# A change to a kernel

A Trainium2 kernel in raw Bass. Each change is traced through the code before it is run; then its result is given, and at the end why.

## The inputs

From the reference program:

~~~python
D_MODEL = 2048
BATCH = 1
SEQ = 512
DEPTH = 1
DEC_BATCH = 8
DEC_SEQ = 8
PAST_LEN = 2048
PAGE_SIZE = 128
ATT_HEADS = 16
ATT_HEAD_DIM = 64
D_ATT = ATT_HEADS * ATT_HEAD_DIM
Q_BLOCK = 128
D_SSM = D_MODEL
SSM_HEAD_DIM = 64
SSM_HEADS = D_SSM // SSM_HEAD_DIM
SSM_GROUPS = 8
SSM_STATE = 128
CONV_WIDTH = 4
CONV_DIM = D_SSM + 2 * SSM_GROUPS * SSM_STATE
SSD_CHUNK = 128
PEER_HEADS = 8
N_KEYS = 128
N_EXPERTS = N_KEYS * N_KEYS
PK_DIM = 256
PK_HALF = PK_DIM // 2
PK_TOPK = 16
PEER_BLOCK = 128
IN_SIZES = (D_ATT, D_ATT, D_ATT, ATT_HEADS, D_SSM, CONV_DIM, SSM_HEADS, D_MODEL, D_MODEL)
N_IN = 3 * D_ATT + ATT_HEADS + D_SSM + CONV_DIM + SSM_HEADS + 2 * D_MODEL
DEEPNORM_ALPHA = (2 * DEPTH) ** 0.25
DEEPNORM_BETA = (8 * DEPTH) ** -0.25
NORM_EPS = 1e-5
CACHE_FORGET_BIAS = 7.0
kernel_name = 'fox_mamba2_peer_hybrid_step'
~~~

The reference program's inputs, by name, type and shape:

~~~text
x_prompt: float32 [1, 512, 2048]
x_sample: float32 [8, 8, 2048]
cache_k: float32 [1, 160, 128, 16, 64]
cache_v: float32 [1, 160, 128, 16, 64]
cache_logf: float32 [1, 160, 128, 16]
state_ssm: float32 [1, 8, 32, 64, 128]
state_conv: float32 [1, 8, 3, 4096]
page_table: int32 [8, 16]
w_in: float32 [1, 2048, 13360]
b_fgate: float32 [1, 16]
conv_w: float32 [1, 4, 4096]
conv_b: float32 [1, 4096]
dt_bias: float32 [1, 32]
a_log: float32 [1, 32]
d_skip: float32 [1, 32]
ssm_norm_w: float32 [1, 2048]
w_br_att: float32 [1, 1024, 2048]
w_br_ssm: float32 [1, 2048, 2048]
w_out: float32 [1, 2048, 2048]
ln1_g: float32 [1, 2048]
ln1_b: float32 [1, 2048]
w_query: float32 [1, 2048, 2048]
sub_keys: float32 [1, 8, 2, 128, 128]
expert_u: float32 [1, 16384, 2048]
expert_v: float32 [1, 16384, 2048]
ln2_g: float32 [1, 2048]
ln2_b: float32 [1, 2048]
~~~

## The kernel

This version passes the check below. Parts that the changes do not touch are left out, as marked.

~~~python
from contextlib import ExitStack
import concourse.bass as bass
from concourse import mybir
F32 = mybir.dt.float32
F32R = mybir.dt.float32r
I32 = mybir.dt.int32
U32 = mybir.dt.uint32
ALU = mybir.AluOpType
ACT = mybir.ActivationFunctionType
AX = mybir.AxisListType.X
ds = bass.ds
P = 128
D = 2048
KT = D // P
TP, NB, TB = 512, 8, 8
TS = NB * TB
T = TP + TS
HALF = T // 2
AH, DH = 16, 64
# ... lines 20 to 22 left out
PH, NK, TOPK = 8, 128, 16
PICKS = PH * TOPK
# ... lines 25 to 31 left out
class Tools:
# ... lines 33 to 37 left out
    def sem(self, name):
        self.sems.append(self.ctx.enter_context(self.nc.semaphore(name)))
        return self.sems[-1]
# ... lines 41 to 48 left out
    def close(self):
        with self.nc.Block() as block:
            @block.gpsimd
            def _(pool):
# ... lines 53 to 64 left out
        sb = lambda n, s, d=F32: ctx.enter_context(nc.sbuf_tensor(n, s, d))
# ... lines 66 to 76 left out
def project_and_prompt(nc, tl, io, dr, early):
# ... lines 78 to 92 left out
    with ExitStack() as ctx:
        sb = lambda n, s, d=F32: ctx.enter_context(nc.sbuf_tensor(n, s, d))
        xh = sb("a_xh", [P, KT, T], F32R)
        xl = sb("a_xl", [P, KT, T], F32R)
# ... lines 97 to 103 left out
        xh_out = tl.sem("a_xh_out")
        xl_out = tl.sem("a_xl_out")
# ... lines 106 to 181 left out
        uh = dr["uT"].rearrange("a (h p) n -> (a h) p n", p=DH)
# ... lines 183 to 191 left out
        with nc.Block() as block:
            @block.sync
            def _(sp):
                sp.dma_start(w[:, 0, :], io["w_in"][0].rearrange("p k n -> p (k n)")).then_inc(w_in[0], 16)
                for q in range(4):
                    sp.dma_start(stage[q], io["xT"][:, 4 * q:4 * q + 4, :].rearrange("p k n -> p (k n)")).then_inc(x_in[q], 16)
                def load_v(i):
                    it = 1 + i
                    b, q = divmod(i, VB)
                    if it >= RING:
                        sp.wait_ge(w_split, it - RING + 1)
                    sp.dma_start(w[:, it % RING, :], io["w_v"][b, :, 4 * q:4 * q + 4, :].rearrange("p k n -> p (k n)")
                                 ).then_inc(w_in[it % RING], 16)
# ... lines 205 to 209 left out
                sp.wait_ge(xl_out, 4)
# ... lines 211 to 226 left out
                for tau in range(1, FIRST):
                    load_tile(tau)
                    sp.dma_start(gate_rows[(tau - 1) * P:tau * P, :], io["zeros"].to_broadcast([P, D])).then_inc(zeroed, 16)
# ... lines 230 to 243 left out
            def _(pe):
                def product(tau, it, slot, wslot):
# ... lines 246 to 249 left out
                    for k in range(KT):
                        if type(tau) is int and tau == 0 and k % 4 == 0:
                            pe.wait_ge(xl_out, k // 4 + 1)
# ... lines 253 to 330 left out
            def _(act):
                def split_x(q):
                    act.wait_ge(x_in[q], 16)
                    nc.scalar.copy(quarter(xh, q), stage[q]).then_inc(xh_out, 1)
                def split(it):
# ... lines 336 to 338 left out
                    nc.scalar.copy(wh[:, it % 2, :], w[:, it % RING, :]).then_inc(wh_out, 1)
                def split_late(r, t):
# ... lines 341 to 343 left out
                    nc.scalar.copy(wh[:, it % 2, :], w[:, it % RING, :]).then_inc(wh_out, 1)
                def evict(tau):
# ... lines 346 to 348 left out
                    nc.scalar.copy(out[:, tau % RING, 0:HALF], acc[:, 2 * (tau % 2), 0:HALF]).then_inc(copied_a, 1)
                def evict_late(r, t):
# ... lines 351 to 353 left out
                    nc.scalar.copy(out[:, tau % RING, 0:HALF], acc[:, 2 * (tau % 2), 0:HALF]).then_inc(copied_a, 1)
                def v_copy(b):
                    act.wait_ge(item_done, 1 + (b + 1) * VB)
                    for i in range(0, 5, 2):
                        nc.scalar.copy(vout[:, b, i, :], acc[:, (2 + 5 * b + i) % 8, :]).then_inc(v_copied_a, 1)
# ... lines 359 to 382 left out
                def load_head(h, k, r):
                    act.dma_start(qraw[:, k % 2, :], uh[ds(h + 2 * Q0, 1), :, 0:TP].rearrange("a p n -> (a p) n")).then_inc(loaded[k % 2], 16)
                    act.dma_start(ka[0:DH, k % 2, :], uh[ds(h + 2 * K0, 1), :, 0:TP].rearrange("a p n -> (a p) n")).then_inc(loaded[k % 2], 16)
# ... lines 386 to 396 left out
                def copy_turned(r, s):
# ... lines 398 to 402 left out
                    nc.scalar.copy(pT[:, s % 2, 0:b + 1, :], p_t[:, 0:n].rearrange("p (j q) -> p j q", q=P)).then_inc(tc_out, 1)
# ... lines 404 to 454 left out
            def _(dve):
                v = nc.vector
                def split_x(q):
                    dve.wait_ge(xh_out, q + 1)
                    v.tensor_tensor(quarter(xl, q), stage[q], quarter(xh, q), ALU.subtract).then_inc(xl_out, 1)
                def split(it, count):
                    dve.wait_ge(wh_out, count)
                    v.tensor_tensor(wl[:, it % 2, :], w[:, it % RING, :], wh[:, it % 2, :], ALU.subtract).then_inc(w_split, 1)
# ... lines 463 to 631 left out
            def _(pool):
# ... lines 633 to 689 left out
def mamba_and_samples(nc, tl, io, dr, early):
    FACN = 5 * 3 * SR
    GC = 4
    RK, RV = 6, 8
# ... lines 694 to 697 left out
    with ExitStack() as ctx:
        sb = lambda n, s, d=F32: ctx.enter_context(nc.sbuf_tensor(n, s, d))
# ... lines 700 to 773 left out
        v_in = [tl.pool_sem(f"e_v_in{s}") for s in range(RV)]
# ... lines 775 to 793 left out
        with nc.Block() as block:
            @block.sync
            def _(sp):
# ... lines 797 to 816 left out
                def load_v(b):
                    t0 = TP + TB * b
                    sp.dma_start(vn[:, :], dr["v_tok"][t0:t0 + TB, :]).then_inc(v_new_in, 16)
# ... lines 820 to 854 left out
            def _(pool):
# ... lines 856 to 862 left out
                def page_v(b, c):
                    n = PAGES * b + c
                    if n >= RV:
                        pool.wait_ge(v_used, n - RV + 1)
                    pool.indirect_dma_start(vr[:, n % RV, :], None, io["cache_v"],
                                            bass.IndirectOffsetOnAxis(ik[:, n:n + 1], axis=0)).then_inc(v_in[n % RV], 16)
# ... lines 869 to 882 left out
            def _(dve):
# ... lines 884 to 975 left out
                def forget_sums():
# ... lines 977 to 979 left out
                    v.tensor_tensor(rev[:, :], rev[:, :], lf[:, :], ALU.subtract).then_inc(rev_out, 1)
# ... lines 981 to 1057 left out
            def _(act):
# ... lines 1059 to 1076 left out
                for g in range(8):
# ... lines 1078 to 1083 left out
                    for u in range(4):
                        act.wait_ge(t_out, 4 * g + u + 1)
                        nc.scalar.copy(pT[:, 4 * u:4 * u + 4, :], e_ps[:, u, :].rearrange("p (c q) -> p c q", q=P)).then_inc(tc_out, 1)
# ... lines 1087 to 1089 left out
                    nc.scalar.copy(pnT[:, :], e_ps[0:TB, 3, 0:P]).then_inc(tnc_out, 1)
# ... lines 1091 to 1100 left out
            def _(pe):
# ... lines 1102 to 1195 left out
                def values(b, u):
                    pe.wait_ge(tc_out, 4 * b + max(2, u + 1))
                    for c in range(4 * u, 4 * u + 4):
                        m = PAGES * b + c
                        pe.wait_ge(v_in[m % RV], 16 * (m // RV) + 16)
# ... lines 1201 to 1250 left out
def front(nc, tl, io, dr, kept):
    NTL = D // P
    KA = DA // P
    W = KT * P
    RW = 3
    S = 2 * PH
# ... lines 1257 to 1259 left out
    COLS = ((0, 2 * P), (2 * P, T))
    NX1 = COLS[1][1] - COLS[1][0]
    with ExitStack() as ctx:
        place = lambda c, n, s, d=F32: c.enter_context(nc.sbuf_tensor(n, s, d))
        sb = lambda n, s: place(ctx, n, s)
        def over(*named):
            with ExitStack() as c:
                return [place(c, *one) for one in named]
        (_, qt, sk, s1, tv, ti, tf, bv, bi, ba, bf, ex, ef, _, ei, gt, iota, _, xT) = over(
            ("f_skip", [P, 1280]), ("f_qt", [P, S, P]), ("f_sk", [P, S, NK]), ("f_s1", [P, S, NK]),
            ("f_tv", [P, S, TOPK]), ("f_ti", [P, S, TOPK], U32), ("f_tf", [P, S, TOPK]), ("f_bv", [P, PH, TOPK]),
            ("f_bi", [P, PH, TOPK], U32), ("f_ba", [P, PH, TOPK], U32), ("f_bf", [P, 2, PH, TOPK]), ("f_ex", [P, 2, PICKS]),
            ("f_ef", [P, PICKS]), ("f_skip2", [P, 256]), ("f_ei", [P, 5, PICKS], I32), ("f_gt", [P, 5, PICKS]), ("f_iota", [P, TOPK]),
            ("f_skip3", [P, 1176]), ("f_xT", [P, KT, 3 * P]))
        kept.qt, kept.sk, kept.ei, kept.gt, kept.iota, kept.xT = qt, sk, ei, gt, iota, xT
# ... lines 1275 to 1282 left out
        _, x1l = over(("f_rr_below", [P, 5, D]), ("f_x1l", [P, KT, T], F32R))
# ... lines 1284 to 1287 left out
        junkB, x1hB = over(("f_junkB", [P, KT, P]), ("f_x1hB", [P, KT, NX1], F32R))
        mixL = place(ctx, "f_mixL", [P, KT, T], F32R)
        w, = over(("f_w", [P, RW, W]))
        wl = place(ctx, "f_wl", [P, RW, W], F32R)
        wh = place(ctx, "f_wh", [P, 2, W], F32R)
        gate, t2 = over(("f_gate", [P, 4, T]), ("f_t2", [P, T]))
        _, kept.x1 = over(("f_skip4", [P, 680]), ("f_x1", [P, 2, D]))
        gb = sb("f_gb", [P, 2, D])
# ... lines 1296 to 1302 left out
        xh_out = tl.sem("f_xh_out")
        xl_out = tl.sem("f_xl_out")
# ... lines 1305 to 1348 left out
        with nc.Block() as block:
            @block.sync
            def _(sp):
# ... lines 1352 to 1383 left out
                for i in range(RW, ITEMS):
# ... lines 1385 to 1400 left out
                    if Q1 + NTL + 5 <= i < Q1 + NTL + 9:
                        ks = slice(4 * (i - Q1 - NTL - 5), 4 * (i - Q1 - NTL - 5) + 4)
                        sp.dma_start(xT[:, ks, :], dr["x1T"][ks, :, P:4 * P].rearrange("k p n -> p k n")).then_inc(kept_in, 16)
# ... lines 1404 to 1407 left out
                    if i == O1 + 3:
                        sp.wait_ge(mixed, 2 * NTL)
                        for b, name in enumerate(("ln1_g", "ln1_b")):
                            sp.dma_start(gb[:, b, :], io[name].to_broadcast([P, D])).then_inc(gb_in, 16)
            @block.tensor
            def _(pe):
                def three(acc_of, parts, k, first_k, last_k):
                    for t, (stationary, moving) in enumerate(parts):
                        last = nc.tensor.matmul(acc_of, stationary, moving, start=(k == first_k and t == 0), stop=(k == last_k and t == 2))
                    return last
                def merge(step, i, half, ks, hi, lo):
                    if step >= 4:
                        pe.wait_ge(mixed, step - 3)
                    for k in range(ks):
                        if step == 0 and k % 2 == 0:
                            pe.wait_ge(xl_out, k // 2 + 1)
                        if step == NTL and k % 4 == 0:
                            pe.wait_ge(xl_out, 4 + k // 4 + 1)
                        at = half * KA * P + k * P
                        a, b = wh[:, i % 2, at:at + P], wl[:, i % RW, at:at + P]
                        for t, (weights, x) in enumerate(((a, hi), (a, lo), (b, hi))):
# ... lines 1429 to 1442 left out
                def out_piece(i):
# ... lines 1444 to 1451 left out
                    for jj, j in enumerate(GROUPS[g]):
                        n = rows_of(j)
                        for kk in range(4):
                            k = 4 * q + kk
                            hi, lo = mixH[:, k, j * P:j * P + n], mixL[:, k, j * P:j * P + n]
                            a, b = wh[:, i % 2, kk * 512:kk * 512 + 512], wl[:, i % RW, kk * 512:kk * 512 + 512]
                            last = three(acc[0:n, out_bank(g, c, jj), :], ((hi, a), (hi, b), (lo, a)), k, 0, KT - 1)
# ... lines 1459 to 1461 left out
                def query(i):
                    m = i - Q1
                    g = m // NTL
                    lo, hi = COLS[g]
# ... lines 1466 to 1473 left out
                    for k in range(KT):
                        a, b = wh[:, i % 2, k * P:(k + 1) * P], wl[:, i % RW, k * P:(k + 1) * P]
                        xh, xl = x1h[g][:, k, :], x1l[:, k, lo:hi]
                        last = three(acc[:, m % 4, 0:hi - lo], ((a, xh), (a, xl), (b, xh)), k, 0, KT - 1)
# ... lines 1478 to 1488 left out
                for i in range(ITEMS):
# ... lines 1490 to 1493 left out
                    elif i < O1:
                        merge(NTL + i - M2, i, 0, KT, xsh, xsl).then_inc(item_done, 1)
# ... lines 1496 to 1506 left out
            def _(act):
                def split(i):
# ... lines 1509 to 1511 left out
                    for h in range(2):
                        nc.scalar.copy(wh[:, i % 2, h * W // 2:(h + 1) * W // 2], w[:, i % RW, h * W // 2:(h + 1) * W // 2]).then_inc(wh_out, 1)
                def split_xa(q):
                    act.wait_ge(xa_in[q], 16)
                    nc.scalar.copy(xah[:, 2 * q:2 * q + 2, :], xa[:, 2 * q:2 * q + 2, :]).then_inc(xh_out, 1)
                def split_xs(q):
                    act.wait_ge(xs_in[q], 16)
                    nc.scalar.copy(xsh[:, 4 * q:4 * q + 4, :], xs[:, 4 * q:4 * q + 4, :]).then_inc(xh_out, 1)
# ... lines 1520 to 1522 left out
                def mix_hi(n):
                    act.wait_ge(mixed, NTL + n + 1)
                    nc.scalar.copy(mixH[:, n, :], mixT[:, n, :]).then_inc(mixh_out, 1)
# ... lines 1526 to 1541 left out
                def copy_turned(m):
# ... lines 1543 to 1545 left out
                    nc.scalar.copy(x1T[:, 4 * q:4 * q + 4, j * P:j * P + n],
                                   acc[:, 6 + m % 2, :].rearrange("p (a c) -> p a c", c=P)[:, :, 0:n]).then_inc(copied, 1)
                def x1_hi_first(half):
                    act.wait_ge(tok_stored, 32)
                    act.wait_ge(copied, 8)
                    nc.scalar.copy(x1h[0][:, 8 * half:8 * half + 8, :], x1T[:, 8 * half:8 * half + 8, 0:2 * P]).then_inc(x1h_out, 1)
                def x1_hi(j):
                    n = rows_of(j)
                    act.wait_ge(copied, 4 * j + 4)
                    nc.scalar.copy(x1h[1][:, :, (j - 2) * P:(j - 2) * P + n], x1T[:, :, j * P:j * P + n]).then_inc(x1h_out, 1)
                def copy_query(m):
                    lo, hi = COLS[m // NTL]
# ... lines 1558 to 1560 left out
                    if m < NTL:
                        nc.scalar.copy(qt[:, m, :], acc[:, m % 4, 0:P])
                    else:
                        if (m - NTL) % 8 == 0:
                            act.wait_ge(scored, (m - NTL) // 8 + 1)
                        nc.scalar.copy(qt[:, m - NTL, 0:TS], acc[:, m % 4, 2 * P:2 * P + TS])
                    nc.scalar.copy(qo[:, m % 4, 0:hi - lo], acc[:, m % 4, 0:hi - lo])
                    act.drain().then_inc(q_out, 1)
                def copy_scores(half):
                    act.wait_ge(scored, half + 1)
                    nc.scalar.copy(s1[:, 8 * half:8 * half + 8, :].rearrange("p a b -> p (a b)"),
# ... lines 1572 to 1616 left out
            def _(dve):
                v = nc.vector
                halves = lambda x: x.rearrange("p (h c) -> p h c", h=2)
                def split(i):
                    for h in range(2):
                        dve.wait_ge(wh_out, 2 * i + h + 1)
                        part = slice(h * W // 2, (h + 1) * W // 2)
                        last = v.tensor_tensor(wl[:, i % RW, part], w[:, i % RW, part], wh[:, i % 2, part], ALU.subtract)
                    last.then_inc(w_split, 1)
                def split_xa(q):
                    dve.wait_ge(xh_out, q + 1)
                    k = slice(2 * q, 2 * q + 2)
                    v.tensor_tensor(xal[:, k, :], xa[:, k, :], xah[:, k, :], ALU.subtract).then_inc(xl_out, 1)
                def split_xs(q):
                    dve.wait_ge(xh_out, 4 + q + 1)
                    k = slice(4 * q, 4 * q + 4)
                    v.tensor_tensor(xsl[:, k, :], xs[:, k, :], xsh[:, k, :], ALU.subtract).then_inc(xl_out, 1)
# ... lines 1634 to 1645 left out
                def mix_lo(n):
                    dve.wait_ge(mixh_out, n + 1)
                    v.tensor_tensor(mixL[:, n, :], mixT[:, n, :], mixH[:, n, :], ALU.subtract).then_inc(mix_split, 1)
                def add_residual(g, c, i, item):
# ... lines 1650 to 1656 left out
                    part = rr[0:n, j, c * 512:c * 512 + 512]
                    v.scalar_tensor_tensor(part, part, ALPHA, acc[0:n, out_bank(g, c, i), :], ALU.mult, ALU.add,
                                           accum_out=st[0:n, j, c:c + 1]).then_inc(summed, 1)
                def mean(j):
# ... lines 1661 to 1664 left out
                    v.tensor_scalar(st[0:n, j, 5:6], st[0:n, j, 4:5], -1.0 / D, None, ALU.mult).then_inc(mean_out, 1)
                def variance(j):
                    n = rows_of(j)
                    dve.wait_ge(squares, j + 1)
                    v.tensor_scalar(st[0:n, j, 7:8], st[0:n, j, 6:7], 1.0 / D, EPS, ALU.mult, ALU.add).then_inc(var_out, 1)
# ... lines 1670 to 1675 left out
                def weight(j):
                    n = rows_of(j)
                    dve.wait_ge(scaled, j + 1)
                    v.tensor_tensor(rr[0:n, j, :], rr[0:n, j, :], gb[0:n, 0, :], ALU.mult)
                    dve.drain()
                def bias(j):
                    n = rows_of(j)
                    v.tensor_tensor(rr[0:n, j, :], rr[0:n, j, :], gb[0:n, 1, :], ALU.add).then_inc(normed, 1)
                def x1_lo_first(half):
                    k = slice(8 * half, 8 * half + 8)
# ... lines 1686 to 1688 left out
                    v.tensor_tensor(x1l[:, k, 0:2 * P], x1T[:, k, 0:2 * P], x1h[0][:, k, :], ALU.subtract).then_inc(x1_split, 1)
                def x1_lo(j):
# ... lines 1691 to 1693 left out
                    v.tensor_tensor(x1l[:, :, j * P:j * P + n], x1T[:, :, j * P:j * P + n], x1h[1][:, :, (j - 2) * P:(j - 2) * P + n],
                                    ALU.subtract).then_inc(x1_split, 1)
                def top(step, src, lo, hi, vals, idx):
                    for i in range(lo, hi):
# ... lines 1698 to 1724 left out
                def route_first(piece):
# ... lines 1726 to 1728 left out
                    if piece < 6:
                        half, part = piece // 3, piece % 3
                        if part == 0:
                            dve.wait_ge(s_copied, half + 1)
                        for step in ((0, 1), (2, 3), (4,))[part]:
# ... lines 1734 to 1741 left out
                    for step, lo in (((0, 0), (1, 0), (2, 0)), ((3, 0), (4, 0), (0, 4)), ((1, 4), (2, 4), (3, 4)), ((4, 4),)
                                     )[piece - 6] if 6 <= piece < 10 else ():
                        top(step, wide, lo, lo + 4, bv, bi)
                    if piece == 9:
                        dve.wait_ge(item_done, Q1 + NTL)
                        dve.wait_ge(iota_in, 16)
                        v.tensor_tensor(gt[:, 0, :].rearrange("p (h k) -> p h k", h=PH), bv[:, :, :],
                                        bv[:, :, 0:1].to_broadcast([P, PH, TOPK]), ALU.subtract)
                    if 9 <= piece < 13:
                        numbers((piece - 9) // 2, (piece - 9) % 2)
                    if piece == 13:
                        v.scalar_tensor_tensor(ef[:, :], ex[:, 0, :], float(NK), ex[:, 1, :], ALU.mult, ALU.add)
                        dve.drain()
                        v.tensor_copy(ei[:, 0, :], ef[:, :])
# ... lines 1756 to 1759 left out
                for i in range(ITEMS):
# ... lines 1761 to 1765 left out
                    elif O1 < i <= Q1 and out_of(i - 1)[2] == 3:
                        g, c, _ = out_of(i - 1)
# ... lines 1768 to 1805 left out
            def _(pool):
# ... lines 1807 to 1816 left out
                def store_query(m):
                    lo, hi = COLS[m // NTL]
                    pool.wait_ge(q_out, m + 1)
                    pool.dma_start(dr["qT"][m % NTL, :, lo:hi], qo[:, m % 4, 0:hi - lo]).then_inc(q_stored[m % 4], 16)
# ... lines 1821 to 1836 left out
                pool.wait_ge(tok_stored, 80)
                for j in range(5):
                    pool.wait_ge(turned_stored[j], 16)
                for k in range(4):
# ... lines 1841 to 1847 stand in the diff
    DENSE = (1, 2)
    LATE = 3
    SLOT = {0: 0, 4: 1, LATE: 2}
    ND = 3 * P
    NV = 2 * P
    RV = 4
# ... lines 1854 to 1860 stand in the diff
    GATES_AT = {6: 0, 8: 1, 15: 2, 24: 3, 43: 4}
    SUMS_AT = {16: 0, 25: 1}
    with ExitStack() as ctx:
        sb = lambda n, s, d=F32: ctx.enter_context(nc.sbuf_tensor(n, s, d))
        def over(*named):
            with ExitStack() as c:
                return [c.enter_context(nc.sbuf_tensor(n, sh, d)) for n, sh, d in named]
        hs = sb("i_hs", [P, 3, PICKS])
        cf = sb("i_cf", [P, 3, PICKS])
        junk = sb("i_junk", [P, 512])
        sb("i_qt_room", [P, S, P])
        _, s1 = over(("i_sk_room", [P, S, NK], F32), ("i_s1", [P, S, NK], F32))
# ... lines 1873 to 1876 left out
        tv, ti, tf, bv, bi, ba, bf, ex, ef = over(
            ("i_tv", [P, S, TOPK], F32), ("i_ti", [P, S, TOPK], U32), ("i_tf", [P, S, TOPK], F32), ("i_bv", [P, PH, TOPK], F32),
            ("i_bi", [P, PH, TOPK], U32), ("i_ba", [P, PH, TOPK], U32), ("i_bf", [P, 2, PH, TOPK], F32), ("i_ex", [P, 2, PICKS], F32),
            ("i_ef", [P, PICKS], F32))
        sum3 = sb("i_sum3", [P, D])
        sb("i_kept_room", [P, 10 * PICKS + TOPK])
        qt, sk, ei, gt, iota, xT, x1 = kept.qt, kept.sk, kept.ei, kept.gt, kept.iota, kept.xT, kept.x1
        hx = sb("i_hx", [P, 5, PICKS], I32)
        ed = sb("i_ed", [P, 2, PICKS])
# ... lines 1886 to 1897 stand in the diff
        p_s, p_h = ps[:, 0:2, :], ps[:, 2:4, :]
        acc = ps[:, 4:8, :].rearrange("p a n -> p (a n)")
        rest = {0: x1[:, 0, :], 4: x1[:, 1, :], 3: x1[:, 0, :], 1: x1[:, 1, :], 2: qt.rearrange("p a b -> p (a b)")}
# ... lines 1901 to 1906 left out
        routed = tl.sem("i_routed")
        best = tl.sem("i_best")
        gate_e = tl.sem("i_gate_e")
# ... lines 1910 to 1915 stand in the diff
        row_in = [tl.pool_sem(f"i_row_in{k}") for k in range(R)]
        row_used = tl.sem("i_row_used")
        placed = tl.pool_sem("i_placed")
# ... lines 1919 to 1931 left out
        v_in = [tl.sem(f"i_v_in{k}") for k in range(RV)]
        vh_out = tl.sem("i_vh_out")
        vl_out = tl.sem("i_vl_out")
# ... lines 1935 to 1944 left out
        place = {j: p for p, j in enumerate(ORDER)}
        done = {j: p for p, j in enumerate(FIN)}
        first_v = {0: P + HP, 4: 2 * P + HP, LATE: 3 * P}
        h_flat = dr["Ha"].rearrange("g p r n -> (g p r n)").unsqueeze(1)
        w_flat = dr["Wd"].rearrange("g p r n -> (g p r n)").unsqueeze(1)
        v_rows = io["expert_v"].rearrange("(g p r) d -> g r p d", p=P, r=2)
        adds_by = lambda e: 0 if e < 6 else min(PICKS, (e - 5) * 9 // 8)
        gelu_at = [5] + [4 + 16 * u * 8 // 9 for u in range(1, 8)]
        with nc.Block() as block:
            @block.sync
            def _(sp):
                for e in range(2):
                    sp.dma_start(ut[:, e, :], io["u_tiles"][e].rearrange("p k n -> p (k n)")).then_inc(ut_in[e], 16)
                sp.dma_start(tcol[:, :], io["tcol"]).then_inc(const_in, 16)
                for e in range(2, RU):
                    sp.dma_start(ut[:, e, :], io["u_tiles"][e].rearrange("p k n -> p (k n)")).then_inc(ut_in[e], 16)
# ... lines 1961 to 1964 left out
                def gate_tiles(n):
                    if n >= 2:
                        sp.wait_ge(gl_out, n - 1)
                    sp.dma_start(hb[:, n % 2, :, :], dr["Ha"][n, :, :, 0:NV]).then_inc(hw_in[n % 2], 16)
# ... lines 1969 to 1985 stand in the diff
                                sp.wait_ge(h_stored[m], 16)
                            gate_tiles(0)
                            gate_tiles(1)
                        sp.wait_ge(e_done, e - RU + 1 + 4)
                        sp.dma_start(ut[:, e % RU, :], io["u_tiles"][e].rearrange("p k n -> p (k n)")).then_inc(ut_in[e % RU], 16)
# ... lines 1991 to 1993 left out
                keys(2)
                tiles(SCORES_AT[1] + 1, SCORES_AT[2] + 1)
                keys(3)
# ... lines 1997 to 2009 stand in the diff
                    sp.wait_ge(h_stored[m], 16 * (NE // 4))
                gate_tiles(2)
                for e in range(4, NE):
                    load_v(e)
# ... lines 2014 to 2031 left out
            def _(pe):
                pe.sem_inc(e_done, 4)
# ... lines 2034 to 2041 left out
                            last = nc.tensor.matmul(p_s[0:n, i // 4, (i % 4) * NK:(i % 4 + 1) * NK], qt[:, 8 * half + i, 0:n],
                                                    sk[:, 8 * half + i, :], start=True, stop=True)
                        last.then_inc(scored, 1)
# ... lines 2045 to 2054 stand in the diff
                    if e == 0:
                        pe.wait_ge(s_copied, 8)
                        pe.wait_ge(h_out, NE + 2)
                    if r == 0:
                        pe.wait_ge(gl_out, n + 1)
                    pe.wait_ge(vl_out, e + 1)
                    for i in range(2):
                        if e == 0 and i == 1:
                            pe.wait_ge(hi_out, 1)
                        cols = slice(i * P, i * P + P)
                        for t, (g, v) in enumerate(((gh, vh), (gh, vl), (gl, vh))):
                            for c in range(4):
                                last = nc.tensor.matmul(ps[:, 4 * i + c, :], g[:, n % 2, r, cols], v[:, e % 2, 512 * c:512 * c + 512],
                                                        start=(e == 0 and t == 0), stop=(e == NE - 1 and t == 2))
                        if e == NE - 1:
                            last.then_inc(tile_done, 1)
                    if e < NE - 1:
# ... lines 2072 to 2077 left out
                for e in range(NE):
                    dense_v(e)
            @block.scalar
            def _(act):
                act.sem_inc(h_out, 2)
                def copy_scores(p):
# ... lines 2084 to 2086 left out
                    for half in range(2):
                        act.wait_ge(scored, 2 * p - 2 + half + 1)
                        nc.scalar.copy(s1[0:n, 8 * half:8 * half + 8, :].rearrange("p a b -> p (a b)"),
# ... lines 2090 to 2095 left out
                def evict(e):
                    m = e % 4
                    act.wait_ge(e_done, e + 1 + 4)
# ... lines 2099 to 2106 stand in the diff
                    nc.scalar.activation(cf[:, SLOT[LATE], a:b], hs[:, SLOT[LATE], a:b], ACT.Gelu).then_inc(gelu_out, 1)
                def gate_gelu(n):
                    act.wait_ge(hw_in[n % 2], 32 * (n // 2) + 32)
                    nc.scalar.activation(hb[:, n % 2, :, :], hb[:, n % 2, :, :], ACT.Gelu).then_inc(act_g, 1)
                def gate_hi(n):
                    act.wait_ge(mul_out, n + 1)
                    if n >= 2:
                        act.wait_ge(v_done, 2 * n - 2)
                    nc.scalar.copy(gh[:, n % 2, :, :], hb[:, n % 2, :, :]).then_inc(gh_out, 1)
                def v_hi(e):
# ... lines 2117 to 2123 stand in the diff
                    for q in range(4):
                        act.drain()
                        last = nc.scalar.activation(junk[0:n, :], rest[j][0:n, 512 * q:512 * q + 512], ACT.Square,
                                                    bias=st[0:n, j, 1:2], accum_out=st[0:n, j, 2 + q:3 + q])
                    last.then_inc(squares, 1)
                def root(j):
# ... lines 2130 to 2135 stand in the diff
                            gate(p)
                        if p and SCORES_AT[p] == r:
                            copy_scores(p)
# ... lines 2139 to 2150 left out
                act.wait_ge(e_done, NE + 4)
                for m in range(4):
                    act.wait_ge(h_stored[m], 16 * (NE // 4))
                v_hi(0)
                for e in range(NE):
                    n = e // 2
                    if e + 1 < NE:
# ... lines 2158 to 2182 left out
            def _(dve):
                v = nc.vector
                dve.sem_inc(row_used, R)
                def top16(n, src, lo, hi, vals, idx):
                    for i in range(lo, hi):
                        v.max(vals[0:n, i, 0:8], src(i))
                    dve.drain()
                    for i in range(lo, hi):
                        v.max_index(idx[0:n, i, 0:8], vals[0:n, i, 0:8], src(i))
                    dve.drain()
                    for i in range(lo, hi):
                        v.match_replace(src(i), vals[0:n, i, 0:8], src(i), LOW)
                    dve.drain()
                    for i in range(lo, hi):
                        v.max(vals[0:n, i, 8:16], src(i))
                    dve.drain()
                    for i in range(lo, hi):
# ... lines 2200 to 2219 left out
                def route(p, part):
# ... lines 2221 to 2223 left out
                    if part == 0:
                        dve.wait_ge(s_copied, 2 * p - 1)
                        top16(n, lambda i: s1[0:n, i, :], 0, 8, tv, ti)
                    if part == 1:
# ... lines 2228 to 2236 left out
                    if part == 2:
                        top16(n, wide, 0, 4, bv, bi)
                    if part == 3:
                        top16(n, wide, 4, 8, bv, bi)
                        v.tensor_tensor(gv, bv[0:n, :, :], bv[0:n, :, 0:1].to_broadcast([n, PH, TOPK]), ALU.subtract).then_inc(best, 1)
                    if part == 4:
# ... lines 2243 to 2245 left out
                    if part == 5:
# ... lines 2247 to 2249 left out
                        v.tensor_copy(ei[0:n, j, :], ef[0:n, :])
                        if j in DENSE:
                            v.tensor_copy(ed[:, DENSE.index(j), :], ef[:, :])
                        if p >= 2:
                            v.tensor_scalar(hx[0:n, j, :], ef[0:n, :], float(ND if j == LATE else NV), tcol[0:n, j - 1:j], ALU.mult, ALU.add)
                        dve.drain().then_inc(routed, 1)
                    if part == 6:
# ... lines 2257 to 2268 left out
                def dot(j, k, m):
                    dve.wait_ge(row_in[m % R], 16 * (m // R + 1))
                    v.tensor_tensor_reduce(row[:, m % R, :], row[:, m % R, :], acc, 1.0, 0.0, ALU.mult, ALU.add,
                                           hs[:, SLOT[j], k:k + 1]).then_inc(row_used, 1)
                def add(j, k):
                    m = first_v[j] + k
                    dve.wait_ge(row_in[m % R], 16 * (m // R + 1))
                    if k == 0:
                        v.tensor_scalar(sums[j], row[:, m % R, :], cf[:, SLOT[j], 0:1], None, ALU.mult).then_inc(row_used, 1)
                    else:
                        v.scalar_tensor_tensor(sums[j], row[:, m % R, :], cf[:, SLOT[j], k:k + 1], sums[j], ALU.mult, ALU.add).then_inc(row_used, 1)
# ... lines 2280 to 2286 left out
                    v.tensor_tensor(hb[:, n % 2, :, :], hb[:, n % 2, :, :], wb[:, n % 2, :, :], ALU.mult).then_inc(mul_out, 1)
                def gate_lo(n):
                    dve.wait_ge(gh_out, n + 1)
# ... lines 2290 to 2296 stand in the diff
                    v.tensor_scalar(st[0:n, j, 1:2], st[0:n, j, 0:1], -1.0 / D, None, ALU.mult).then_inc(mean_out, 1)
                def finish(j):
                    n = rows_of(j)
# ... lines 2300 to 2321 left out
                def variance(j):
# ... lines 2323 to 2326 left out
                    v.tensor_scalar(st[0:n, j, 7:8], st[0:n, j, 6:7], 1.0 / D, EPS, ALU.mult, ALU.add).then_inc(var_out, 1)
                def norm(j, part):
                    n, p = rows_of(j), done[j]
                    rr = rest[j][0:n, :]
                    if part == 0:
# ... lines 2332 to 2336 left out
                    if part == 1:
                        v.tensor_tensor(rr, rr, gb[0:n, 0, :], ALU.mult)
                    if part == 2:
                        v.tensor_tensor(rr, rr, gb[0:n, 1, :], ALU.add)
                    dve.drain()
                    if part == 2:
                        dve.sem_inc(normed, 1)
                def sum_gates(i, h):
                    for k in range(TOPK * h, TOPK * h + TOPK):
                        q = k % 4 * PICKS
                        v.scalar_tensor_tensor(junk[:, q:q + PICKS], ed[:, i, :], ed[:, i, k:k + 1], gt[:, DENSE[i], :],
# ... lines 2348 to 2351 left out
                def hooks(c):
                    for first, i in SUMS_AT.items():
                        if first <= c < first + PH:
                            sum_gates(i, c - first)
                    for first, p in ROUTE_AT.items():
                        if first <= c < first + 6:
# ... lines 2358 to 2363 stand in the diff
                        dot(0, 8 * c + k, 8 * c + k)
                    hooks(c)
                dve.drain().then_inc(u_dots, 1)
# ... lines 2367 to 2372 left out
                coefs(0, 0, PICKS, 1)
# ... lines 2374 to 2389 left out
                for e in range(NE):
                    n = e // 2
                    if e + 1 < NE:
# ... lines 2393 to 2421 left out
                for j in DENSE:
                    for part in range(3):
                        norm(j, part)
            @block.gpsimd
            def _(pool):
                def gather(m, table, index):
                    pool.wait_ge(row_used, m + 1)
                    pool.indirect_dma_start(row[:, m % R, :], None, table, bass.IndirectOffsetOnAxis(index, axis=0)
                                            ).then_inc(row_in[m % R], 16)
# ... lines 2431 to 2433 left out
                def scatter(s):
                    i, k = s // PICKS, s % PICKS
# ... lines 2436 to 2440 left out
                                            ).then_inc(placed, 16)
                def scatters_by(m):
                    return 0 if m < 144 else PICKS * (m - 143) // 88 if m < 232 else min(2 * PICKS, PICKS + m - 231)
# ... lines 2444 to 2464 stand in the diff
                    pool.wait_ge(h_stored[m], 16 * (NE // 4))
                for k in range(UN):
                    pick(k)
                for k in range(R):
                    gather(first_v[LATE] + k, io["expert_v"], ei[:, LATE, k:k + 1])
                for k in range(PICKS):
                    if k + UN < PICKS:
                        pick(k + UN)
                    if k >= R:
                        gather(first_v[LATE] + k, io["expert_v"], ei[:, LATE, k:k + 1])
OUTS = {"y": (T, D), "kT_out": (8, P, T), "v_tok": (T, DA), "logfT": (AH, T), "ssm_pT": (SG, P, 2 * P),
        "ssm_sT": (SG, P, NB, 2 * P), "convT": (32, P, 27)}
SCRATCH = {"uT": (NT, P, T), "xcT": (32, P, T), "cum": (AH, T), "ncum": (AH, T), "cs": (SH, T), "facg": (SG, P, 60), "mT": (KT, P, T),
           "attT": (8, P, T), "mixT": (KT, P, T), "x1": (T, D), "x1T": (KT, P, T), "qT": (KT, P, T),
# ... lines 2479 to 2484 left out
    tl = Tools(nc, whole)
# ... lines 2486 to 2494 left out
def kernel(**inputs):
# ... lines 2496 to 2501 left out
    x = np.concatenate([a["x_prompt"].reshape(TP, D), a["x_sample"].reshape(TS, D)])
# ... lines 2503 to 2506 left out
    cut = np.cumsum([0, DA, DA, DA, AH, D, 4096, SH, D, D])
    q, k, v, fg, z, xbc, dt, ga, gs = (w_in[:, cut[i]:cut[i + 1]] for i in range(9))
    zeros = lambda *s: np.zeros(s, f32)
    misc = np.concatenate([fg, zeros(D, 16), dt, zeros(D, 64)], axis=1)
# ... lines 2511 to 2534 left out
    arrays = {
        "xT": x.T.reshape(KT, P, T).transpose(1, 0, 2), "x_tok": x, "w_in": tiles(w_all),
        "w_v": v.reshape(KT, P, 2, 512).transpose(2, 1, 0, 3), "gate_par": gate_par, "reset": reset,
# ... lines 2538 to 2548 left out
        "w_out": a["w_out"][0].reshape(KT, P, D).transpose(1, 0, 2), "w_query": tiles(a["w_query"][0]),
        "keysT": a["sub_keys"][0].reshape(2 * PH, NK, P).transpose(2, 0, 1),
        "tcol": (np.arange(P)[:, None] + P * np.arange(3)[None, :]).astype(f32),
        "u_tiles": a["expert_u"][0].reshape(P // 2, P, 2, KT, P).transpose(0, 2, 4, 3, 1).reshape(P, P, KT, P),
        "zeros": zeros(1, D),
        "expert_u": a["expert_u"][0], "expert_v": a["expert_v"][0],
# ... lines 2555 to 2558 left out
    io = {n: nc.dram_tensor("in_" + n, w.shape, mb.dt.from_np(w.dtype), kind="ExternalInput").ap() for n, w in arrays.items()}
# ... lines 2560 to 2570 left out
    return (c(o["y"][:TP].reshape(1, TP, D)), c(o["y"][TP:].reshape(NB, TB, D)),
# ... lines 2572 to 2575 left out
~~~

## The check

Each version is built for the chip and then run in the instruction-level simulator with its race detector on. The run must end, and the outputs must be finite and agree with the reference within bounds. A version can fail by a data race, a semaphore race, a deadlock, NaN or inf, wrong values, a read of memory that it has not written, or a refusal by the build. The simulator fills memory that was never written with NaN and refuses most reads of bytes that still belong to an earlier tile. The race detector takes semaphore waits and drains, with what follows from them, as order. Queue order serves between TensorE's matmuls and transposes, except in the row-tile case below; on another engine it does not order a compute instruction's write after an earlier compute instruction's read, whatever the distance. It also counts as data races, when nothing orders them, two engines on one PSUM bank and 32-partition quadrant, reads included; two matmuls from different row tiles of one tiling mode into one bank and quadrant; and two Pool instructions in which different Q7 cores both read or both write the same 16 partitions, the cores being counted from each operand's start partition. A wait on an engine's compute instruction covers its earlier compute instructions. Most reads of SBUF or PSUM bytes last written under another tensor's name are refused, padding included.

## Change 1, to the kernel above

~~~diff
--- before.py
+++ after.py
@@ -1841,7 +1841,7 @@
                     pool.wait_ge(q_stored[k], 16 * 8)
 def peer(nc, tl, io, dr, kept):
     S = 2 * PH
-    R = 8
+    R = 5
     UN = 16
     ORDER = (0, 4, 1, 2, 3)
     FIN = (0, 4, 3, 1, 2)
@@ -1854,7 +1854,7 @@
     NG = NK * NK // (2 * P)
     HP = PICKS // 2
     NE = NK * NK // P
-    RU = 6
+    RU = 4
     SCORES_AT = {1: 0, 2: 3, 3: 6, 4: 11}
     GATE_AT = {0: 1, 1: 3, 2: 5, 3: 8, 4: 14}
     ROUTE_AT = {0: 1, 8: 2, 17: 3, 33: 4}
@@ -1886,12 +1886,15 @@
         gd = sb("i_gd", [P, 2, PICKS])
         sm = sb("i_sm", [P, 2, PH])
         tcol = sb("i_tcol", [P, 3])
-        _, ho = over(("i_xT_room", [P, KT, ND], F32), ("i_ho", [P, 4, ND], F32))
-        vh = sb("i_vh", [P, 2, D], F32R)
-        vl = sb("i_vl", [P, 2, D], F32R)
-        ut = sb("i_ut", [P, RU, KT * P])
-        gb = ut[:, RU - 2:RU, :]
+        vh, vl, gb = over(("i_vh", [P, 2, D], F32R), ("i_vl", [P, 2, D], F32R), ("i_gb", [P, 2, D], F32))
+        xl = sb("i_xl", [P, KT, ND], F32R)
+        ho = sb("i_ho", [P, 4, ND])
+        xh = sb("i_xh", [P, KT, ND], F32R)
+        uh = sb("i_uh", [P, 2, KT * P], F32R)
+        ut, = over(("i_ut", [P, RU, KT * P], F32))
+        ul = sb("i_ul", [P, RU, KT * P], F32R)
         row = sb("i_row", [P, R, D])
+        sb("i_x1_gap", [P, 512])
         sb("i_x1_room", [P, 2, D])
         st = sb("i_st", [P, 5, 10])
         ps = ctx.enter_context(nc.psum_tensor("i_ps", [P, 8, 512], F32))
@@ -1910,6 +1913,10 @@
         gates_out = tl.sem("i_gates_out")
         x1_in = [tl.sem(f"i_x1_in{k}") for k in range(2)]
         ut_in = [tl.sem(f"i_ut_in{k}") for k in range(RU)]
+        xh_out = tl.sem("i_xh_out")
+        xl_out = tl.sem("i_xl_out")
+        uh_out = tl.sem("i_uh_out")
+        ul_out = tl.sem("i_ul_out")
         e_done = tl.sem("i_e_done")
         h_out = tl.sem("i_h_out")
         h_stored = [tl.sem(f"i_h_stored{k}") for k in range(4)]
@@ -1969,17 +1976,17 @@
                     sp.dma_start(wb[:, n % 2, :, :], dr["Wd"][n]).then_inc(hw_in[n % 2], 16)
                 def load_v(e):
                     if e < RV:
-                        sp.wait_ge(e_done, NE + (-6, -5, -2, -1)[e] + 1 + 4)
+                        sp.wait_ge(e_done, NE - RU + e + 1 + 4)
                     else:
                         sp.wait_ge(vl_out, e - RV + 1)
-                    sp.dma_start(ut[:, (e + 2) % RV, :], v_rows[e // 2, e % 2]).then_inc(v_in[e % RV], 16)
+                    sp.dma_start(ut[:, e % RV, :], v_rows[e // 2, e % 2]).then_inc(v_in[e % RV], 16)
                 def store_y(j):
                     n, p = rows_of(j), done[j]
                     sp.wait_ge(normed, p + 1)
                     sp.dma_start(dr["y"][j * P:j * P + n, :], rest[j][0:n, :]).then_inc(y_out, 16)
                 def tiles(lo, hi):
                     for e in range(max(8 * lo, RU), 8 * hi):
-                        if e == NE - 6:
+                        if e == NE - RU:
                             sp.wait_ge(routed, 4)
                             sp.wait_ge(placed, 16 * 2 * PICKS)
                             for m in range(4):
@@ -1997,13 +2004,10 @@
                 tiles(SCORES_AT[2] + 1, SCORES_AT[3] + 1)
                 keys(4)
                 tiles(SCORES_AT[3] + 1, 16)
-                load_v(0)
-                load_v(1)
-                sp.wait_ge(e_done, NE - 2 + 4)
+                for e in range(RV):
+                    load_v(e)
                 for i, name in enumerate(("ln2_g", "ln2_b")):
                     sp.dma_start(gb[:, i, :], io[name].to_broadcast([P, D])).then_inc(gb_in, 16)
-                load_v(2)
-                load_v(3)
                 sp.wait_ge(hi_out, 1)
                 sp.dma_start(qt[0:TS, :, :].rearrange("p a b -> p (a b)"), x1[TS:P, 1, :]).then_inc(hi_in, 16)
                 for m in range(4):
@@ -2045,10 +2049,15 @@
                 def dense(lo, hi):
                     for e in range(8 * lo, 8 * hi):
                         pe.wait_ge(h_out, e + 1)
-                        pe.wait_ge(ut_in[e % RU], 16 * (e // RU + 1))
                         for k in range(KT):
-                            last = nc.tensor.matmul(p_h[:, e % 2, 0:ND], ut[:, e % RU, k * P:(k + 1) * P], xT[:, k, :],
-                                                    start=(k == 0), stop=(k == KT - 1))
+                            if k % 8 == 0:
+                                pe.wait_ge(ul_out, 2 * e + k // 8 + 1)
+                            if e == 0 and k % 4 == 0:
+                                pe.wait_ge(xl_out, k // 4 + 1)
+                            hi, lo = uh[:, e % 2, k * P:(k + 1) * P], ul[:, e % RU, k * P:(k + 1) * P]
+                            for t, (u, x) in enumerate(((hi, xh), (hi, xl), (lo, xh))):
+                                last = nc.tensor.matmul(p_h[:, e % 2, 0:ND], u, x[:, k, :], start=(k == 0 and t == 0),
+                                                        stop=(k == KT - 1 and t == 2))
                         last.then_inc(e_done, 1)
                 def dense_v(e):
                     n, r = e // 2, e % 2
@@ -2099,8 +2108,19 @@
                     if e >= 4:
                         act.wait_ge(h_stored[m], 16 * (e // 4))
                     nc.scalar.copy(ho[:, m, :], p_h[:, e % 2, 0:ND]).then_inc(h_out, 1)
+                    if e + 2 < NE:
+                        split_u(e + 2)
                     act.wait_ge(h_out, e + 1 + 2)
                     act.dma_start(dr["Ha"][e // 2, :, e % 2, :], ho[:, m, :]).then_inc(h_stored[m], 16)
+                def split_x(q):
+                    nc.scalar.copy(xh[:, 4 * q:4 * q + 4, :], xT[:, 4 * q:4 * q + 4, :]).then_inc(xh_out, 1)
+                def split_u(e):
+                    act.wait_ge(ut_in[e % RU], 16 * (e // RU + 1))
+                    if e >= 2:
+                        act.wait_ge(e_done, e - 1 + 4)
+                    for h in range(2):
+                        part = slice(h * D // 2, (h + 1) * D // 2)
+                        nc.scalar.copy(uh[:, e % 2, part], ut[:, e % RU, part]).then_inc(uh_out, 1)
                 def gelus(u):
                     a, b = UN * u, UN * u + UN
                     act.wait_ge(pick_in[u % 2], 256 * (u // 2 + 1))
@@ -2117,7 +2137,7 @@
                     act.wait_ge(v_in[e % RV], 16 * (e // RV) + 16)
                     if e >= 2:
                         act.wait_ge(v_done, e - 1)
-                    nc.scalar.copy(vh[:, e % 2, :], ut[:, (e + 2) % RV, :]).then_inc(vh_out, 1)
+                    nc.scalar.copy(vh[:, e % 2, :], ut[:, e % RV, :]).then_inc(vh_out, 1)
                 def square(j):
                     n, p = rows_of(j), done[j]
                     act.wait_ge(mean_out, p + 1)
@@ -2130,6 +2150,10 @@
                     n, p = rows_of(j), done[j]
                     act.wait_ge(var_out, p + 1)
                     nc.scalar.activation(st[0:n, j, 8:9], st[0:n, j, 7:8], ACT.Sqrt).then_inc(root_out, 1)
+                for q in range(4):
+                    split_x(q)
+                split_u(0)
+                split_u(1)
                 for r in range(16):
                     for p in range(5):
                         if GATE_AT[p] == r:
@@ -2290,7 +2314,7 @@
                     v.tensor_tensor(gl[:, n % 2, :, :], hb[:, n % 2, :, :], gh[:, n % 2, :, :], ALU.subtract).then_inc(gl_out, 1)
                 def v_lo(e):
                     dve.wait_ge(vh_out, e + 1)
-                    v.tensor_tensor(vl[:, e % 2, :], ut[:, (e + 2) % RV, :], vh[:, e % 2, :], ALU.subtract).then_inc(vl_out, 1)
+                    v.tensor_tensor(vl[:, e % 2, :], ut[:, e % RV, :], vh[:, e % 2, :], ALU.subtract).then_inc(vl_out, 1)
                 def mean(j):
                     n = rows_of(j)
                     dve.drain()
@@ -2358,6 +2382,10 @@
                             route(p, c - first)
                     if c in GATES_AT:
                         route(GATES_AT[c], 6)
+                for q in range(4):
+                    dve.wait_ge(xh_out, q + 1)
+                    v.tensor_tensor(xl[:, 4 * q:4 * q + 4, :], xT[:, 4 * q:4 * q + 4, :], xh[:, 4 * q:4 * q + 4, :], ALU.subtract
+                                    ).then_inc(xl_out, 1)
                 residual(0, 0)
                 for c in range(16):
                     for k in range(8):
@@ -2444,21 +2472,37 @@
                 def scatters(m):
                     for s in range(scatters_by(m - 1), scatters_by(m)):
                         scatter(s)
+                def split_low(e):
+                    for h in range(2):
+                        part = slice(h * D // 2, (h + 1) * D // 2)
+                        pool.wait_ge(uh_out, 2 * e + h + 1)
+                        nc.gpsimd.tensor_tensor(ul[:, e % RU, part], ut[:, e % RU, part], uh[:, e % 2, part], ALU.subtract
+                                                ).then_inc(ul_out, 1)
+                def splits(m):
+                    if m % 3 == 1:
+                        split_low(m // 3 + 1)
                 tl.clear_last(pool)
                 for k in range(PICKS):
                     gather(k, io["expert_u"], ei[:, 0, k:k + 1])
+                    if k == 0:
+                        split_low(0)
+                    splits(k)
                 pool.wait_ge(gates_out, 2)
                 pool.dma_start(ei[TS:P, 4, 0:HP], ei[0:TS, 4, HP:PICKS]).then_inc(moved, 16)
                 pool.dma_start(gt[TS:P, 4, 0:HP], gt[0:TS, 4, HP:PICKS]).then_inc(moved, 16)
                 pool.wait_ge(moved, 32)
                 for k in range(HP):
                     gather(P + k, io["expert_u"], ei[:, 4, k:k + 1])
+                    splits(P + k)
                     scatters(P + k)
                 for k in range(PICKS):
                     gather(first_v[0] + k, io["expert_v"], ei[:, 0, k:k + 1])
+                    splits(first_v[0] + k)
                     scatters(first_v[0] + k)
                 for k in range(HP):
                     gather(first_v[4] + k, io["expert_v"], ei[:, 4, k:k + 1])
+                    if first_v[4] + k < 3 * P - 2:
+                        splits(first_v[4] + k)
                     scatters(first_v[4] + k)
                 pool.wait_ge(routed, 4)
                 for m in range(4):
~~~

### Trace

1. The diff in order.
- `R` 8→5: row slots, `row_in`, the `row_used` seed. `RU` 6→4: `ut` slots and `ut_in`.
- Layout: `vh, vl, gb` overlay `xl, ho, xh`; new `uh`; `ut` overlays new `ul`; `i_x1_gap` added.
- Four semaphores: `xh_out`, `xl_out`, `uh_out`, `ul_out`.
- SP: `load_v` slots and thresholds, the gate at `NE - RU`, and `gb` loaded after four `load_v`.
- PE: three F32R products in place of one.
- ACT: `split_x`, `split_u`; `v_hi` slot. DVE: `v_lo` slot, four `xl` subtractions.
- Pool: `split_low`, and `splits` in the gather loops.

2. Addresses, in floats per partition. Front puts `f_xT` at 1280+3·2048+2048·0+(`f_s1` ends at 7424)+1792+256+640+640+16+1176. The three [P,16,128] tensors end at 1280+6144=7424, so `f_xT` starts at 11944 and ends at 18088. In peer, `i_sum3` must start at 7424 for `kept_room` to meet `ei` at 9472; some left-out lines fill 3328 to 7424. Then 10768, `hx` 11408, `ed` 11664, `gd` 11920, `sm` 11936, and `tcol` padded to 32 bytes gives 11944. The new `xl` therefore covers exactly the bytes of `xT`.

3. New sequence: `xl` 11944–18088, `ho` to 19624, `xh` to 25768, `uh` to 29864, `ul` to 38056, `row` (10240) to 48296, gap to 48808, `x1_room` to 52904, `st` padded to 52960. The old sequence was 11944+8192+12288+16384=48808 for `x1_room`. Thus `kept.x1` still fits its room. The end is 211840 bytes against about 208 KiB, the same end as before. Space closes.

4. Does writing `xl` destroy `xT` too early? ACT copies quarter q and increments `xh_out`; DVE waits `xh_out >= q + 1`, then reads `xT` quarter q and writes the same elements as `xl`. No printed later reader of `xT` remains: PE uses `xh` and `xl`. PE takes `xl_out >= k // 4 + 1` at e=0, values 1 to 4. In-place subtraction is elementwise at equal addresses. `xh` starts at 19624, outside `xT`. PE reads bytes last written as `i_xl`, under that name.

5. `ut` and `ul` share bytes too. Tile e=0: the DMA writes `ut[0]`; ACT waits `ut_in` 16 and copies halves, `uh_out` 1, 2; Pool waits `2 * e + h + 1`, subtracts its half, `ul_out` 1, 2; PE at k=0 waits 1, at k=8 waits 2. ACT may be reading half 1 while Pool writes half 0: disjoint. Reload e=4 waits `e_done >= 5`, that is seed 4 plus tile 0. Middle, e=62: slot 2, `ut_in` 16·16; ACT waits `e_done >= 65`, so tile 60 is done before `uh[0]` is rewritten. PE tile 60 itself waited on Pool's subtraction, so Pool's read of `uh` is ordered. Last, e=127: `ul_out` 256. A second write to `ul` of the same slot follows the same chain. Every operand is SBUF, legal for GpSimd; both inputs start at partition 0.

6. Names in `dense`: `hi, lo = ...` rebinds the parameters. `range(8 * lo, 8 * hi)` is evaluated once before the body, so the loop is unharmed. N=384 fits one bank; start only at k=0,t=0, stop only at k=15,t=2.

7. Tail overlays. `vh` (11944–16040) lies in `xl`; ACT waits `e_done, NE + 4` before `v_hi(0)`. `vl` (16040–20136) crosses `xl`, `ho` and the start of `xh`; ACT also waits for every `h_stored` before `vh_out`, and DVE waits for `vh_out`. `gb` (20136–24232) lies in `xh`; SP has passed `load_v(3)`, which waits `NE - 4 + 3 + 1 + 4 = NE + 4`, all 128 tiles. `load_v(e)` for e=0..3 overwrites slot e, last held by tile 124+e; 124%4=0 matches. `v_hi` and `v_lo` use the same `e % RV`.

8. Split indices on Pool: m=1 gives tile 1, m=4 gives 2, m=379 gives 127; m=382 would give 128 and `< 3 * P - 2` excludes it. The loops cover m=0..127, 128..191, 192..319, 320..383 without a hole. Tile 0 follows gather 0.

9. Does Pool now close a cycle with DVE, ACT and PE? After n rows used, gather m passes if 5+n ≥ m+1. DVE in the hook of chunk c has used 8c+8 rows, so Pool reaches m=8c+12.
- c=8 needs scores(2) at r=3, so 24 tiles, and gate(1), also r=3: Pool reaches 76, having split tile 26.
- c=15, gate(2), r=5, 40 tiles: m=132, tile 44.
- c=17, scores(3), r=6, 48 tiles: m=148, tile 50.
- c=24, gate(3), r=8, 64 tiles: m=204, tile 68.
- c=33, scores(4), r=11, 88 tiles: m=276, tile 92.
- c=43, gate(4), r=14, 112 tiles: m=356, tile 119.
Each has margin.

10. The opposite direction: ACT waiting in gate(p) for `best`. gate(1) before evict 24 needs c=3, m≤31, tile 11. gate(2) before evict 40 needs c=11, m≤95, tile 32. gate(3) before 64 needs c=20, m≤167, tile 56. gate(4) before 112 needs c=36, m≤295, tile 99. None needs a tile behind the wait. The round at which ACT takes the gelu of tiles 0 and 4 is left out; `coefs(0, ...)` near m=192 would need it by about r=8. That cannot be closed from printed lines.

11. SP at e=124 waits `placed` for 256 scatters, reached at m=359. Pool's splits before that end at tile 120, already loaded. `split_u(124)` inside evict(122) precedes the store of tile 122, but the visible SP wait there is only `h_stored[m], 16`, tiles 0..3. No cycle. `evict(e)` calling `split_u(e + 2)` needs a load gated on tile e-2, done.

12. `R=5`: the seed is `dve.sem_inc(row_used, R)`, so gather m waits for row m-5; `row_in[m % R]` reaches 16(m//R+1), one DMA in flight per slot. The tail loops also use `R`.

13. Weighing: layouts, thresholds and overlays agree exactly. The riskiest new access is Pool's write of `ul` over `ut` while ACT and PE share the slots; `pool.wait_ge(uh_out, 2 * e + h + 1)` with ACT's `e_done, e - 1 + 4` closes it. The remaining doubt is a deadlock through the unseen gelu position. The forecast is a pass.

Verdict before the run: it passes the check (chance of passing: 80 in 100).

### Result

The version passed the check. It also gave the right result on a Trainium2 chip.

## Why change 1 passed

A near version read memory that it had not written, or went out of bounds:

~~~text
RuntimeError: Attempt to read data for sbuf tensor i_ul (id: 159) accessed memory that's potentially conflicting with
  - i_ut (line 1867, 
~~~

From that version to this one:

~~~diff
--- before.py
+++ after.py
@@ -2482,12 +2482,9 @@
                     if m % 3 == 1:
                         split_low(m // 3 + 1)
-                for k in range(R):
+                tl.clear_last(pool)
+                for k in range(PICKS):
                     gather(k, io["expert_u"], ei[:, 0, k:k + 1])
-                    if k == 2:
+                    if k == 0:
                         split_low(0)
-                    splits(k)
-                tl.clear_last(pool)
-                for k in range(R, PICKS):
-                    gather(k, io["expert_u"], ei[:, 0, k:k + 1])
                     splits(k)
                 pool.wait_ge(gates_out, 2)
~~~

`ul_out` is one running count. PE waits `ul_out, 2 * e + k // 8 + 1` and takes that as proof that the halves of tile `e` are in `ul[:, e % RU]`. This holds only if Pool issues `split_low` in tile order, and the near version did not.

Here `if k == 0:` runs `split_low(0)` before `splits(1)` calls `split_low(1)`. Later calls fall at m = 4, 7, … up to 379 for tile 127, and `first_v[4] + k < 3 * P - 2` drops m = 382. The counts are therefore 1, 2 for tile 0 and 3, 4 for tile 1.

The near version had `if k == 2:`, while `splits(1)` had already run at k = 1. `split_low(1)` came first and its two increments met PE's waits for 1 and 2 at tile 0. Slot 0 then still held bytes written as `i_ut`. The message names a read of `i_ul` in conflict with `i_ut`; the slot and tile are not named, so they are likely. That the move of `tl.clear_last(pool)` plays no part is likely too, since its body is left out.

The rule that a count proves data only in issue order of its increments comes from the code; the refusal comes from the message. The near version on a chip: not run.

The trace in hindsight. The forecast was right. Step 8 decided it: "m=1 gives tile 1" and "Tile 0 follows gather 0" place tile 0 first. It never said that PE's waits on `ul_out` depend on that order, and step 5 used counts 1, 2 for tile 0 without giving the reason.

Recounted: tiles 26, 44, 50, 68, 92, 119 in step 9; 11, 32, 56, 99 in step 10; 211840 bytes in step 3.

Step 2 rested on left-out lines for floats 3328 to 7424. Step 10 left open where ACT runs the gelu before `coefs(0, 0, PICKS, 1)`; the run shows no deadlock there.

To carry over. When a producer's calls are spread through another loop and consumers wait on one running count, list the first calls in issue order and check that the nth increment belongs to the nth piece the consumer reads.
